# A change to a kernel

A Trainium2 kernel in raw Bass. Each change is traced through the code before it is run; then its result is given, and at the end why.

## The inputs

From the reference program:

~~~python
D_MODEL = 1024
BATCH = 1
SEQ = 256
DEPTH = 2
N_MIXERS = 4
N_MEM = 256
EPS = 1e-6
NEG = -1e30
D_FF = ((8 * D_MODEL // 3 + 255) // 256) * 256
POOL_WINDOWS = (2, 4, 8, 16)
POOL_GROUP = D_MODEL // len(POOL_WINDOWS)
NSA_HEADS = 16
NSA_KV_HEADS = 4
NSA_HEAD_DIM = D_MODEL // NSA_HEADS
NSA_CMP_BLOCK = 32
NSA_CMP_STRIDE = 16
NSA_SEL_BLOCK = 64
NSA_N_SELECT = 16
NSA_WINDOW = 512
NSA_CMP_HIDDEN = 4 * NSA_HEAD_DIM
NSA_Q_BLOCK = 64
NSA_KV_WIDTH = NSA_KV_HEADS * NSA_HEAD_DIM
NSA_FORCE = 1e4
NSA_IN_WIDTH = D_MODEL + 6 * NSA_KV_WIDTH + 3 * NSA_HEADS
GLA_HEADS = 4
GLA_DK = D_MODEL // 2 // GLA_HEADS
GLA_DV = D_MODEL // GLA_HEADS
GLA_GATE_RANK = 16
GLA_TAU = 16.0
GLA_CHUNK = 64
GLA_IN_WIDTH = 2 * GLA_HEADS * GLA_DK + 2 * GLA_HEADS * GLA_DV + GLA_GATE_RANK
CONV_WIDTH = 31
XATTN_HEADS = 4
XATTN_HEAD_DIM = D_MODEL // XATTN_HEADS
F32 = jnp.float32
DEPTH_2 = 1
HEAD_DIM = 64
DIFF_HEADS = 4
DIFF_V_DIM = 2 * HEAD_DIM
DSA_HEADS = 4
DSA_LATENT = 128
def setup_inputs(seed=0):
    out = dict(first_inputs(seed))
    for name, value in second_inputs(seed + 1).items():
        if name != "x":
            out[name + "_2"] = value
    return out
def setup_inputs(seed=0):
    import zlib
    import numpy as np
    out = dict(_drawn_inputs(seed))
    spreads = {}
    factors = {'ffn1_norm': 3.989,
     'mix_norm': 3.039,
     'xattn_norm': 8.0,
     'mem_norm': 8.0,
     'ffn2_norm': 5.268,
     'pool_b': 2.711,
     'norm_mix_2': 4.531,
     'gate_b_2': 8.0,
     'diff_lambda_2': 6.101,
     'diff_subln_2': 8.0,
     'dsa_kv_norm_2': 8.0,
     'norm_mlp_2': 3.582}
    for name, (base, spread) in spreads.items():
        noise = np.random.default_rng([zlib.crc32(name.encode()), seed]).standard_normal(out[name].shape)
        drawn = base * np.exp(spread * noise) if base else spread * noise
        out[name] = __import__('jax').numpy.asarray(drawn.astype(out[name].dtype))
    for name, factor in factors.items():
        out[name] = (out[name] * factor).astype(out[name].dtype)
    return out
~~~

## The kernel

This version passes the check below. Parts that the changes do not touch are left out, as marked.

~~~python
import math
from contextlib import ExitStack
import numpy as np
import concourse.bass as bass
from concourse import mybir
F32 = mybir.dt.float32
F32R = mybir.dt.float32r
ALU = mybir.AluOpType
ACT = mybir.ActivationFunctionType
AX = mybir.AxisListType.X
P = 128
D = 1024
S = 256
# ... lines 14 to 73 left out
def build(nc, A, out):
    ds = bass.ds
    with ExitStack() as ctx:
# ... lines 77 to 95 left out
        ps = ctx.enter_context(nc.psum_tensor("ps", [P, 8, 512], F32))
# ... lines 97 to 106 left out
        q_turned, q_kept, merged = (sem(n) for n in ("q_turned", "q_kept", "merged"))
# ... lines 108 to 112 left out
        pool_step, dve_step = sem("pool_step"), sem("dve_step")
# ... lines 114 to 130 left out
        branch_done, branch_kept, mask_row = sem("branch_done"), sem("branch_kept"), sem("mask_row")
# ... lines 132 to 172 left out
        bgate = area[:, 3072:9216].rearrange("p (t n) -> p t n", t=T)
# ... lines 174 to 209 left out
        def norm_banks(m):
            return (2, 3, 0, 1) if m in (4, 8, 9) else (0, 1, 2, 3)
# ... lines 212 to 242 left out
        def program(e):
            for l in L:
# ... lines 245 to 248 left out
                e.norm(5 * l + 2, turn=l > 0)
# ... lines 250 to 271 left out
            e.norm(13, turn=False, keep=True)
        @block.sync
        def _(sp):
# ... lines 275 to 305 left out
            class Sp:
                def norm(self, m, mem=False, turn=True, keep=False, modulate=False):
# ... lines 308 to 447 left out
        def _(pool):
# ... lines 449 to 478 left out
            class Pool:
                def norm(self, m, mem=False, turn=True, keep=False, modulate=False):
# ... lines 481 to 565 left out
                def wide_inputs(self):
                    enter()
                    for t in range(T):
                        spread(bgate[:, t, :], A["gate_b_2"][0], gate_b_in)
# ... lines 570 to 607 left out
        def _(act):
# ... lines 609 to 664 left out
            class Act:
                def norm(self, m, mem=False, turn=True, keep=False, modulate=False):
                    if fresh[0]:
                        stages.next()
                        fresh[0] = False
                        for t in range(T):
# ... lines 671 to 677 left out
                            if turn:
                                turned(norm_banks(m), (2 * t, 2 * t + 1))
# ... lines 680 to 946 left out
                def wide_inputs(self):
                    enter()
                    def evac(c, b):
# ... lines 950 to 960 left out
                        return act.activation(bgate[:, :, at], bgate[:, :, at], ACT.Sigmoid)
                    def rectify(c):
# ... lines 963 to 965 left out
                        for turn, (at, t) in enumerate(((2, 1), (5, 0))):
                            if c == at:
                                act.wait_ge(index_scored, turn + 1)
# ... lines 969 to 1135 left out
        def _(dve):
# ... lines 1137 to 1146 left out
            def step(ins):
                ins.then_inc(dve_step, 1)
                dve.wait_ge(dve_step, steps.next())
            def split_half(slot, part):
                if part == 0:
                    dve.wait_ge(hi_ready[slot], uses.next(slot))
                half = slice(1024 * part, 1024 * part + 1024)
                ins = dve.tensor_tensor(wlo[:, slot, half], raw[:, slot, half], whi[:, slot, half], ALU.subtract)
                if part:
                    ins.then_inc(lo_ready[slot], 1)
            def split(slot, n=None, doubled=False):
                if n is None:
                    n = uses.next(slot)
                dve.wait_ge(hi_ready[slot], n)
                if doubled:
                    hi, of = twice(slot)
                    lo = wlo[:, slot, :].rearrange("p (g a n) -> p g a n", a=2, n=64)
                else:
                    hi, of, lo = whi[:, slot, :], raw[:, slot, :], wlo[:, slot, :]
                dve.tensor_tensor(lo, of, hi, ALU.subtract).then_inc(lo_ready[slot], 1)
            def chunks(count, evac, doubled=(), after=None, within=None, inner=None):
                for c in range(count):
                    if c + 1 == count and within:
                        split(2 * (count % 2))
                        within[0]()
                        split(2 * (count % 2) + 1)
                        within[1]()
                    elif c + 1 == count:
                        next_slabs(2 * (count % 2))
                    if c + 1 < count:
                        for s in range(2):
                            split(2 * ((c + 1) % 2) + s, doubled=c + 1 in doubled)
                    if inner:
                        inner(c)
                    pair = 2 * (c % 2)
                    done.next(pair)
                    dve.wait_ge(consumed[pair + 1], done.next(pair + 1))
                    evac(c, half_of_banks(chunk_no.n)).then_inc(dve_evac, 1)
                    chunk_no.next()
                    if after:
                        after(c)
            def next_slabs(first=0):
                for s in range(first, first + 2):
                    split(s)
            def lower(b, dst_hi, dst_lo, src):
                dve.wait_ge(aT_hi_made, c_turned.next())
                dve.tensor_tensor(dst_lo, src, dst_hi, ALU.subtract).then_inc(aT_made, 1)
            def ada_rows(m, n, ks):
                acc = ada_acc(m, n)
                for k in ks:
                    w = raw[:, 3, 256 * k:256 * k + 256]
                    if k == 0:
                        if n == 0:
                            dve.wait_ge(cond_made, 1)
                        dve.wait_ge(ada_landed, 32 * (n + 1))
                        if n >= 4:
                            dve.wait_ge(ada_out[n % 4], 16 * (n // 4))
                        ins = dve.tensor_scalar(acc, w, condT[:, 0:1], None, ALU.mult)
                    else:
                        dve.wait_ge(ada_row, 7 * n + k)
                        ins = dve.scalar_tensor_tensor(out=acc, in0=w, scalar=condT[:, k:k + 1], in1=acc,
                                                       op0=ALU.mult, op1=ALU.add)
                    ins.then_inc(ada_used if k == KD - 1 else ada_row, 1)
            ada_sums = Count()
            halves, tails = Count(), Count()
            class Dve:
                rest = None
                def update_rest(self):
                    if self.rest:
                        self.rest()
                    self.rest = None
                def scale_gain(self, m):
                    dve.wait_ge(gain_in[m % 2], 16 * (m // 2 + 1))
                    dve.wait_ge(mod_kept, 8)
                    step(dve.scalar_tensor_tensor(out=gain[:, m % 2, :], in0=mod[:, 1024:2048], scalar=1.0,
                                                  in1=gain[:, m % 2, :], op0=ALU.add, op1=ALU.mult))
                def norm(self, m, mem=False, turn=True, keep=False, modulate=False):
                    if self.rest:
                        stages.next()
                    else:
                        enter()
                    self.norms = m
                    dve.wait_ge(gain_in[m % 2], 16 * (m // 2 + 1))
                    src = xn if mem else x
                    to = x if keep else xn
                    if modulate:
                        dve.wait_ge(mod_kept, 10)
                    for t in range(T):
                        if t:
                            self.update_rest()
                        if t and turn and m:
                            self.lower_rows(norm_banks(m), (0, 1))
                        self.weigh_tile(m, t, src, to, modulate)
                    if m == 0:
                        split(0)
                        self.lower_rows(range(4))
                    elif turn:
                        self.lower_rows(norm_banks(m), (2, 3))
                    leave()
                    if m == 0:
                        split(1)
                def weigh_tile(self, m, t, src, to, modulate=False):
                    dve.wait_ge(rstd_made, 2 * m + t + 1)
                    for c, done_with in enumerate((cols_normed, rows_normed)):
                        half = slice(512 * c, 512 * c + 512)
                        last = dve.scalar_tensor_tensor(out=to[:, t, half], in0=src[:, t, half], scalar=rstd[:, t:t + 1],
                                                        in1=gain[:, m % 2, half], op0=ALU.mult, op1=ALU.mult)
                        if modulate:
                            step(last)
                            last = dve.tensor_tensor(xn[:, t, half], xn[:, t, half], mod[:, half], ALU.add)
                        last.then_inc(done_with, 1)
                def rows(self, m, src):
                    self.norms = m
                    dve.wait_ge(gain_in[m % 2], 16 * (m // 2 + 1))
                    for t in range(T):
                        self.weigh_tile(m, t, src, xn)
                def lower_rows(self, banks, some=range(4)):
                    for b in some:
                        bank, t, k = banks[b], b // 2, 4 * (b % 2)
                        at = (slice(None), slice(k, k + 4), slice(t * P, (t + 1) * P))
                        lower(b, aT_hi[at], aT_lo[at], ps[:, bank, :].rearrange("p (k n) -> p k n", k=4))
                def kv(self, l):
                    enter()
                    def evac(c, b):
                        if c == 3:
                            self.lower_rows((2, 3, 6, 7))
                        if c < 2:
                            return dve.tensor_copy(kT[:, 4 * c + 2:4 * c + 4, :], ps[:, b + 1, :])
                        return dve.tensor_copy(vm[:, 1, 512 * (c - 2):512 * (c - 1)], ps[:, b + 1, :])
                    chunks(4, evac, after=lambda c: self.rows(5 * l + 1, x) if c == 1 else None)
                    leave()
                def ffn(self, w_in, w_out, mem=False, last=False):
                    enter()
                    rounds = FF // HI
                    ub, db, fb = list(uses.n), list(done.n), c_ffn.n
                    def gate_tile(i, t):
                        dve.wait_ge(silu_made, 2 * (fb + i) + t + 1)
                        dve.tensor_tensor(hs[:, t, HI:2 * HI], hs[:, t, 0:HI], ps[:, 4 + t, HI:2 * HI], ALU.mult)\
                           .then_inc(hid_made, 1)
                    def first_half(i):
                        gate_tile(i, 0)
                        gate_tile(i, 1)
                    def second_half(i):
                        dve.wait_ge(hT_hi_made, fb + i + 1)
                        dve.tensor_tensor(hT_lo[:, 0:2, :], ps[:, 6, :].rearrange("p (k n) -> p k n", k=2),
                                          hT_hi[:, 0:2, :], ALU.subtract).then_inc(hT_made, 1)
                    plain = 0
                    if ada_sums.n < 3 * ada_each:
                        plain = ada_each
                        for i in range(ada_each):
                            n = ada_sums.next() - 1
                            if mem and i == 0:
                                gate_tile(0, 0)
                                split(0, ub[0] + 1)
                                gate_tile(0, 1)
                            else:
                                split(0, ub[0] + i + 1)
                                first_half(i)
                            split(1, ub[1] + i + 1)
                            ada_rows(self.norms, n, range(3))
                            second_half(i)
                            split(2, ub[2] + i + 1)
                            ada_rows(self.norms, n, range(3, KD))
                    if mem:
                        self.rows(5, xn)
                    if last:
                        gate_tile(0, 0)
                        split(0, ub[0] + 1)
                        gate_tile(0, 1)
                        split(1, ub[1] + 1)
                        second_half(0)
                        split(2, ub[2] + 1)
                    for begin, end in ((1, 4), (4, rounds - 1)) if last else ((plain, rounds - 1),):
                        if last and begin == 4:
                            g = gain[:, 1, :]
# ... lines 1322 to 1324 left out
                            step(dve.scalar_tensor_tensor(out=g, in0=mod[:, 1024:2048], scalar=1.0, in1=g, op0=ALU.add, op1=ALU.mult))
                            step(dve.tensor_tensor(g, g, gain[:, 0, :], ALU.mult))
# ... lines 1327 to 1342 left out
                    if mem:
                        self.lower_rows((4, 5, 6, 7))
# ... lines 1345 to 1369 left out
                def head(self):
                    stages.next()
                    dve.wait_ge(mod_kept, 4)
                    for t in range(T):
                        dve.wait_ge(rstd_made, 20 + 2 * (t + 1))
                        for c, done_with in enumerate((cols_normed, rows_normed)):
                            half = slice(512 * c, 512 * c + 512)
                            step(dve.scalar_tensor_tensor(out=xn[:, t, half], in0=x[:, t, half], scalar=root_out[:, 2 * t + 1:2 * t + 2],
# ... lines 1378 to 1382 left out
                        self.lower_rows(range(4), (2 * t, 2 * t + 1))
# ... lines 1384 to 1387 left out
                def pool(self):
                    enter()
                    dve.wait_ge(mix_in, 48)
                    step(dve.tensor_tensor(pool_b, pool_b, pool_s, ALU.mult))
# ... lines 1392 to 1397 left out
                    def add(t):
                        y = xn[:, t, :].rearrange("p (c n) -> p c n", c=2)
                        step(dve.tensor_tensor(y, ps[:, 4 + 2 * t:6 + 2 * t, :], pool_s.rearrange("p (c n) -> p c n", c=2), ALU.mult))
# ... lines 1401 to 1426 left out
                def cross_weigh(self, u):
                    b = 2 * (u % 4)
                    dve.wait_ge(exped, units.n + u + 1)
                    step(dve.reciprocal(rec4[:, b:b + 1], den4[:, b:b + 1]))
# ... lines 1431 to 1447 left out
                def project(self, w, gated=False, part=None):
                    enter()
                    if gated:
                        self.lower_rows((2, 3, 6, 7), (0, 1))
                        split(1)
                        self.lower_rows((2, 3, 6, 7), (2, 3))
                        dve.wait_ge(ada_ready, 7)
                        dve.wait_ge(mod_kept, 6)
                    def add(c, t):
                        at, y = x[:, t, 512 * c:512 * c + 512], ps[:, banks[c] + t, :]
                        if gated:
                            step(dve.tensor_tensor(hs[:, t, :], y, out_gate[:, 512 * c:512 * c + 512], ALU.mult))
# ... lines 1460 to 1487 left out
                def nsa_inputs(self):
                    enter()
                    def evac(c, b):
# ... lines 1491 to 1493 left out
                        if c in (3, 4):
                            v = c - 3
                            if c == 3:
                                step(dve.tensor_copy(posT, ps[:, b + 2, 0:32]))
# ... lines 1498 to 1531 left out
                def nsa_attend(self):
# ... lines 1533 to 1544 left out
                    def weigh(u):
# ... lines 1546 to 1548 left out
                        step(dve.reciprocal(rec4[:, b:b + 2], den4[:, b:b + 2]))
# ... lines 1550 to 1560 left out
                    def centre_cmp():
                        mask = cst[:, C_CMP:C_CMP + 32].rearrange("p (t n) -> p t n", t=T)[:, :, 0:N_CMP]
                        dve.wait_ge(cmp_scored, 2)
                        for par in range(2):
                            scores = ps[:, 6 + par, 0:256].rearrange("p (t h n) -> p t h n", t=T, h=NSA_H // 2)[:, :, :, 0:N_CMP]
                            step(dve.tensor_tensor(cmpP[:, :, par::2, :], scores,
                                                   mask.unsqueeze(2).to_broadcast([P, T, NSA_H // 2, N_CMP]), ALU.add))
                        step(dve.tensor_reduce(cmp_max, cmpP, AX.X, ALU.max))
                        dve.tensor_tensor(cmpP, cmpP, cmp_max.unsqueeze(3).to_broadcast(every), ALU.subtract)\
                            .then_inc(cmp_centred, 1)
                    def weigh_cmp():
                        dve.wait_ge(cmp_exped, 1)
                        step(dve.tensor_reduce(cmp_rec, cmpP, AX.X, ALU.add))
                        step(dve.reciprocal(cmp_rec, cmp_rec))
                        step(dve.tensor_tensor(cmp_rec, cmp_rec, gates[:, :, 0::3], ALU.mult))
# ... lines 1576 to 1593 left out
                def wide_inputs(self):
                    enter()
                    def evac(c, b):
# ... lines 1597 to 1610 left out
                        at = bgate[:, :, 512 * max(c - 1, 0):512 * max(c - 1, 0) + 512]
                        return dve.tensor_tensor(at, at, ps[:, b:b + 2, :], ALU.add)
                    def choose(c):
                        if c == 1:
                            dve.wait_ge(lam_made, 1)
                            step(dve.tensor_tensor(neg_lam, lam2[:, 1:2], lam2[:, 0:1], ALU.subtract))
                            step(dve.tensor_scalar(neg_lam, neg_lam, -LAM_INIT, None, ALU.add))
# ... lines 1618 to 1622 left out
                        if c in (5, 8):
                            step(dve.tensor_scalar(sel[t], work[t].rearrange("p (k n) -> p k n", n=P), -2.0e38, NEG,
# ... lines 1625 to 1636 left out
                def index_sums(self, t):
                    w = P * (t + 1)
                    wk = work[t]
                    for h in (0, 4, 1, 5, 2, 6, 3, 7):
# ... lines 1641 to 1648 left out
                        if h < 7:
                            step(last)
                    last.then_inc(index_read, 1)
                    dve.wait_ge(index_read, 2 - t)
                    step(dve.tensor_tensor(wk, wk, cst[:, C_CAUSAL + S - w:C_CAUSAL + S], ALU.add))
                def index_top(self, t, rounds):
                    for _ in range(rounds):
                        step(dve.max(top8[t], work[t]))
                        step(dve.match_replace(work[t], top8[t], work[t], -BIG))
# ... lines 1658 to 1661 left out
                def diff(self):
# ... lines 1663 to 1674 left out
                    def weigh(u):
# ... lines 1676 to 1678 left out
                        step(dve.reciprocal(rec[:, b:b + 2], den[:, b:b + 2]))
                        step(dve.tensor_tensor(rec[:, b + 1:b + 2], rec[:, b + 1:b + 2], neg_lam, ALU.mult))
                        step(dve.tensor_scalar(p1, p1, rec[:, b + 1:b + 2], None, ALU.mult))
# ... lines 1682 to 1692 left out
                def sparse_inputs(self):
                    enter()
                    sq = xnf[:, 0:1024]
                    step(dve.tensor_tensor(sq, hsf, hsf, ALU.mult))
# ... lines 1697 to 1700 left out
                            return dve.tensor_copy(cv, ps[:, b:b + 2, P:P + 256])
                        if c == 1:
                            return dve.tensor_scalar(bqT[:, 2:4, :], ps[:, b + 1, :].rearrange("p (k n) -> p k n", k=2),
                                                     P ** -0.5, None, ALU.mult)
                        return dve.tensor_copy(ckT, ps[:, b + 1, :].rearrange("p (k n) -> p k n", k=2))
                    def norm_results(c):
                        if c == 0:
                            dve.wait_ge(powered, 1)
                            o8 = hsf.rearrange("p (u e) -> p u e", u=8)
                            step(dve.tensor_tensor(o8, o8, rstd8.unsqueeze(2).to_broadcast([P, 8, P]), ALU.mult))
                            dve.tensor_tensor(o8, o8, subln.unsqueeze(1).to_broadcast([P, 8, P]), ALU.mult)                               .then_inc(branch_kept, 1)
                            self.keep_bias(1)
                            dve.wait_ge(row_in, 48)
                            dve.wait_ge(powered, 2)
                            for t in range(T):
                                last = dve.scalar_tensor_tensor(out=kvn[:, t, :], in0=kvn[:, t, :], scalar=lat_rstd[:, t:t + 1],
                                                                in1=kv_gain, op0=ALU.mult, op1=ALU.mult)
                            last.then_inc(branch_kept, 1)
                        if c == 1:
                            dve.wait_ge(branch_done, 1)
                            dve.tensor_copy(yT[:, 2:4, :], ps[:, 3, :].rearrange("p (k n) -> p k n", k=2)).then_inc(yT_kept, 1)
                            self.keep_bias(2)
                    def keep_keys(c):
                        if c == 1:
                            dve.wait_ge(branch_kept, 3)
                            dve.tensor_copy(kvT, ps[:, half_of_banks(chunk_no.n + 1), 0:S]).then_inc(kvT_made, 1)
                    chunks(3, evac, after=norm_results, inner=keep_keys,
                           within=(lambda: [self.sparse_top(u) for u in range(4)],
                                   lambda: [self.sparse_weigh(u) for u in range(4)]))
                    leave()
                def sparse_top(self, u):
                    kind, h, t, w = sparse_unit(u)
                    dve.wait_ge(scored, units.n + u + 1)
                    if u >= 4:
                        dve.wait_ge(probs_turned, units.n + u - 3)
                    if kind == "moba":
                        b = moba_bias[:, h, S - w:S]
                    else:
                        dve.wait_ge(masked, t + 1)
                        b = dsa_bias[t][:, h, 0:w]
                    dve.tensor_tensor_reduce(Ps[u % 4][:, 0:w], ps[:, sparse_bank[u % 4], 0:w], b, -1.0, BIG, ALU.add, ALU.min,
                                             nmx[:, u % 4:u % 4 + 1]).then_inc(maxed, 1)
                def sparse_weigh(self, u):
                    w, b = sparse_unit(u)[3], u % 4
                    dve.wait_ge(exped, units.n + u + 1)
                    step(dve.reciprocal(rec[:, b:b + 1], den[:, b:b + 1]))
                    dve.tensor_scalar(Ps[b][:, 0:w], Ps[b][:, 0:w], rec[:, b:b + 1], None, ALU.mult).then_inc(weighed, 1)
                def sparse(self):
                    enter()
                    of_moba = half_of_banks(chunk_no.n - 1)
                    def out_lo(t):
                        at = (slice(None), slice(4, 6), slice(t * P, (t + 1) * P))
                        lower(0, aT_hi[at], aT_lo[at], ps[:, of_moba + 1, 0:256].rearrange("p (k q) -> p k q", k=2))
                    for u in range(4, 7):
                        self.sparse_top(u)
                    for u in range(4, 16):
                        self.sparse_weigh(u)
                        if u + 3 < 16:
                            self.sparse_top(u + 3)
                        if last_dsa(u - 4):
                            out_lo(sparse_unit(u - 4)[2])
                    dve.wait_ge(aT_hi_made, c_turned.next())
                    dve.tensor_tensor(aTf_lo[:, 0:1024], yTf[:, 0:1024], aTf_hi[:, 0:1024], ALU.subtract).then_inc(aT_made, 1)
                    units.next(16)
                    groups.next(8)
                    lower(0, aT_hi[:, 6:8, :], aT_lo[:, 6:8, :], ps[:, of_moba, :].rearrange("p (k q) -> p k q", k=2))
                    leave()
                def merge(self):
                    stages.next()
                    split(0)
                    split(1)
                    for s in range(4):
                        done.next(s)
                    for br in range(3):
                        dve.wait_ge(branch_done, 4 + br)
                        for t in range(T):
                            g = bgate[:, t, 1024 * br:1024 * br + 1024].rearrange("p (c n) -> p c n", c=2)
                            y = ps[:, 4 * (br % 2) + 2 * t:4 * (br % 2) + 2 * t + 2, :]
                            m = xn[:, t, :].rearrange("p (c n) -> p c n", c=2)
                            if br == 0:
                                last = dve.tensor_tensor(m, y, g, ALU.mult)
                                continue
                            last = dve.tensor_tensor(g, y, g, ALU.mult)
                        last.then_inc(branch_kept, 1)
                        if br:
                            dve.wait_ge(branch_kept, 3 + br + 1)
                            for t in range(T):
                                g = bgate[:, t, 1024 * br:1024 * br + 1024]
                                last = dve.tensor_tensor(xn[:, t, :], xn[:, t, :], g, ALU.add)
                                if br == 2:
                                    last.then_inc(merged, 1)
                            if br == 1:
                                step(last)
                    leave()
                    split(0)
                def mlp(self):
                    enter()
                    rounds = 8
                    ub, db, fb = list(uses.n), list(done.n), c_ffn.n
                    self.mlp_tile(0, 0, fb)
                    split(0, ub[0] + 1)
                    self.mlp_tile(0, 1, fb)
                    split(1, ub[1] + 1)
                    self.mlp_turned(0, fb)
                    split(2, ub[2] + 1)
                    split(3, ub[3] + 1)
                    with dve.Fori(1, rounds - 1) as i:
                        split(0, ub[0] + i + 1)
                        self.mlp_round(i, fb)
                        split(1, ub[1] + i + 1)
                        self.mlp_turned(i, fb)
                        split(2, ub[2] + i + 1)
                        split(3, ub[3] + i + 1)
                    for s in range(4):
                        uses.n[s] += rounds - 1
                    self.mlp_round(rounds - 1, fb)
                    split(0)
                    split(1)
                    hid = ps[:, 6:8, :].rearrange("p b (k n) -> p b k n", k=4)
                    dve.wait_ge(tail_hi, tails.next())
                    dve.tensor_tensor(hT_lo[:, :, 0:P], hid[:, 0], hT_hi[:, :, 0:P], ALU.subtract).then_inc(tail_made, 1)
                    dve.wait_ge(hT_hi_made, fb + rounds)
                    dve.tensor_tensor(hT_lo[:, :, P:S], hid[:, 1], hT_hi[:, :, P:S], ALU.subtract).then_inc(hT_made, 1)
                    for s in range(4):
                        done.n[s] += (rounds + 1, rounds + 1, rounds - 1, rounds - 1)[s]
                    def add(t):
                        y = xn[:, t, :]
                        step(dve.tensor_tensor(y.rearrange("p (c n) -> p c n", c=2), ps[:, 2 * t:2 * t + 2, :],
                                               out_gate.rearrange("p (c n) -> p c n", c=2), ALU.mult))
                        dve.tensor_tensor(x[:, t, :], x[:, t, :], y, ALU.add).then_inc(x_half, 1)
                    def add_second():
                        dve.wait_ge(consumed[1], done.n[1])
                        add(1)
                    dve.wait_ge(mod_kept, 12)
                    dve.wait_ge(half_done, halves.next())
                    add(0)
                    self.rest = add_second
                    leave()
                def mlp_tile(self, i, t, fb):
                    dve.wait_ge(silu_made, 2 * (fb + i) + t + 1)
                    dve.tensor_tensor(hs[:, t, :], hs[:, t, :], ps[:, 4 + t, :], ALU.mult).then_inc(hid_made, 1)
                def mlp_round(self, i, fb):
                    self.mlp_tile(i, 0, fb)
                    self.mlp_tile(i, 1, fb)
                def mlp_turned(self, i, fb):
                    dve.wait_ge(hT_hi_made, fb + i + 1)
                    dve.tensor_tensor(hT_lo[:, :, :], ps[:, 6:8, :].rearrange("p b (k n) -> p (b k) n", k=2), hT_hi[:, :, :],
                                      ALU.subtract).then_inc(hT_made, 1)
            program(Dve())
        @block.tensor
        def _(pe):
            stages, uses = Count(), Uses()
            c_turned, c_ffn = Count(), Count()
            units, groups, chunk_no, tails = Count(), Count(), Count(), Count()
            def enter():
                if stages.n:
                    pe.wait_ge(stage_act, stages.n)
                    pe.wait_ge(stage_dve, stages.n)
                stages.next()
            def parts(o, lh, ll, rh, rl, start, stop):
                pe.matmul(o, lh, rl, start=start, stop=False, skip_group_check=True)
                pe.matmul(o, ll, rh, start=False, stop=False, skip_group_check=True)
                return pe.matmul(o, lh, rh, start=False, stop=stop, skip_group_check=True)
            def chunk(pair, n, outs, ready=None, between=None, rows_from=None, half=None):
                before = chunk_no.next() - 2
                if before >= 0:
                    pe.wait_ge(act_evac, before)
                    pe.wait_ge(dve_evac, before)
                slabs = [uses.next(pair + s) for s in range(2)]
                for j, (kind, *a, o) in enumerate(outs):
                    for k in range(KD):
                        s, r = k // 4, k % 4
                        if between and (j, k) in between:
                            between[j, k]()
                        if j == 0 and r == 0:
                            pe.wait_ge(lo_ready[pair + s], slabs[s])
# ... lines 1877 to 1918 left out
            class Pe:
                later = None
                def turn_later(self):
                    if self.later:
                        self.later()
                    self.later = None
                def turn_first(self, normed, banks, sums=False):
# ... lines 1926 to 1932 left out
                    self.later = second
# ... lines 1934 to 1936 left out
                def norm(self, m, mem=False, turn=True, keep=False, modulate=False):
# ... lines 1938 to 1943 left out
                    if turn:
                        self.turn_first(2 * m, norm_banks(m), m == 12)
# ... lines 1946 to 1957 left out
                def ffn(self, w_in, w_out, mem=False, last=False):
# ... lines 1959 to 1962 left out
                    ahead = self.later is not None
                    def up_part(i, s, t, later=False):
# ... lines 1965 to 1967 left out
                        for r in range(4):
                            k = 4 * s + r
                            if later and r == 0:
# ... lines 1971 to 1990 left out
                    def turn(i):
# ... lines 1992 to 2015 left out
                    turn(0)
# ... lines 2017 to 2020 left out
                    turn(1)
                    with pe.Fori(2, rounds - 1) as i:
                        up(i)
                        down(i - 1)
                        turn(i)
# ... lines 2026 to 2102 left out
                def cross(self, l):
                    stages.next()
                    of_values = half_of_banks(chunk_no.n - 1)
                    def turn(u):
# ... lines 2107 to 2123 left out
                    for u in range(4):
                        turn(u)
# ... lines 2126 to 2131 left out
                    for u in range(4, 8):
                        turn(u)
# ... lines 2134 to 2138 left out
                def project(self, w, gated=False, part=None):
                    stages.next()
                    if gated:
                        pe.wait_ge(branch_kept, 5)
                        for n in range(4):
                            sum_parts(6 + n, 4 + n)
                        def turn_merged(t):
                            pe.wait_ge(merged, t + 1)
# ... lines 2147 to 2152 left out
                        self.later = second
# ... lines 2154 to 2204 left out
                def nsa_attend(self):
# ... lines 2206 to 2218 left out
                    def turn(u):
# ... lines 2220 to 2260 left out
                    for p in range(16):
                        if p + 2 < 16:
                            score_pair(p + 2)
                        turn(2 * p)
                        turn(2 * p + 1)
# ... lines 2266 to 2309 left out
                def diff(self):
# ... lines 2311 to 2329 left out
                    def turn(u):
# ... lines 2331 to 2339 left out
                    for u in range(8):
                        turn(u)
# ... lines 2342 to 2348 left out
                def sparse_inputs(self):
# ... lines 2350 to 2353 left out
                    def turn_results():
                        pe.wait_ge(branch_kept, 1)
# ... lines 2356 to 2360 left out
                    def turn_keys():
                        pe.wait_ge(act_evac, chunk_no.n - 1)
                        pe.wait_ge(dve_evac, chunk_no.n - 1)
                        pe.wait_ge(branch_kept, 2)
                        for t in range(T):
                            last = pe.transpose(ps[:, b, P * t:P * t + P], kvn[:, t, :], ident)
                        last.then_inc(branch_kept, 1)
# ... lines 2368 to 2389 left out
                def sparse(self):
                    stages.next()
                    mobas, dsas = Count(), Count()
                    of_moba = half_of_banks(chunk_no.n - 1)
                    def turn(u):
                        w = sparse_unit(u)[3]
                        if u >= 2:
                            pe.wait_ge(probs_kept, units.n + u - 1)
                        pe.wait_ge(weighed, units.n + u + 1)
                        for m in range(w // P):
                            last = pe.transpose(ps[:, 4 - of_moba + u % 2, P * m:P * m + P], Ps[u % 4][:, P * m:P * m + P], ident)
                        last.then_inc(probs_turned, 1)
                    def values(u):
                        kind, h, t, w = sparse_unit(u)
                        if kind == "dsa" and h < 3:
                            return
                        pe.wait_ge(probs_kept, units.n + u + 1)
                        if kind == "moba":
                            j = mobas.next() - 1
                            c = S * (h // 2) + P * t
                            for m in range(t + 1):
                                last = pe.matmul(ps[64 * (h % 2):64 * (h % 2) + 64, of_moba, c:c + P], cv[:, m, 64 * h:64 * h + 64],
                                                 moba_PT[j % 2][:, P * m:P * m + P], start=m == 0, stop=m == t)
                            last.then_inc(pv_done, 1)
                            return
                        if t:
                            pe.wait_ge(aT_made, c_turned.n + 1)
                        for m in range(t + 1):
                            last = pe.matmul(ps[:, of_moba + 1, :], kvn[:, m, :], PTd[:, :, m, :], start=m == 0, stop=m == t)
                        last.then_inc(lat_done, 1)
                    def expand():
                        pe.wait_ge(lat_kept, dsas.next())
                        for h in range(4):
                            last = pe.matmul(ps[64 * (h % 2):64 * (h % 2) + 64, of_moba + 1, P * (h // 2):P * (h // 2) + P],
                                             w_uv[:, h, :], o_lat[:, P * h:P * h + P], start=True, stop=True)
                        last.then_inc(branch_done, 1)
                    for u in range(16):
                        turn(u)
                        if u == 0:
                            pe.wait_ge(act_evac, chunk_no.n)
                            pe.wait_ge(dve_evac, chunk_no.n)
                        if u + 4 < 16:
                            self.sparse_score(u + 4)
                        if u:
                            values(u - 1)
                        if last_dsa(u - 2):
                            expand()
                    values(15)
                    units.next(16)
                    groups.next(8)
                def merge(self):
                    stages.next()
                    pe.wait_ge(maxed, units.n)
                    for br in range(3):
                        if br < 2:
                            pe.wait_ge(aT_made, c_turned.next((3, 1)[br]))
                        if br == 2:
                            pe.wait_ge(branch_kept, 4)
                        for s in ((2, 3), (0,), (1,))[br]:
                            pe.wait_ge(lo_ready[s], uses.next(s))
                        for c in range(2):
                            for t in range(T):
                                o, tok = ps[:, 4 * (br % 2) + 2 * t + c, :], slice(t * P, (t + 1) * P)
                                n = (4, 2, 2)[br]
                                for k in range(n):
                                    kk = (0, 4, 6)[br] + k
                                    s, at = (2 + c, 512 * k) if br == 0 else (br - 1, 1024 * k + 512 * c)
                                    last = parts(o, aT_hi[:, kk, tok], aT_lo[:, kk, tok], whi[:, s, at:at + 512],
                                                 wlo[:, s, at:at + 512], k == 0, k == n - 1)
                            if br == 0:
                                last.then_inc(consumed[2 + c], 1)
                        if br:
                            last.then_inc(consumed[br - 1], 1)
                        pe.drain().then_inc(branch_done, 1)
                def mlp(self):
                    stages.next()
                    rows_ready = c_turned.n - 4
                    rounds = 8
                    ub, fb = list(uses.n), c_ffn.n
                    ahead = self.later is not None
                    def up_part(i, s, t, later=False):
                        pe.wait_ge(lo_ready[s], ub[s] + i + 1)
                        h, lw = (w[:, s, :].rearrange("p (k n) -> p k n", k=4) for w in (whi, wlo))
                        tok = slice(t * P, (t + 1) * P)
                        for r in range(4):
                            k = 4 * s + r
                            if later and r == 0:
                                self.turn_later()
                            last = parts(ps[:, 4 + t, :], aT_hi[:, k, tok], aT_lo[:, k, tok], h[:, r, :],
                                         lw[:, r, :], k == 0, k == KD - 1)
                        if t:
                            last.then_inc(consumed[s], 1)
                        elif s:
                            last.then_inc(gate_half, 1)
                    def up(i):
                        for s, t in ((0, 0), (0, 1), (1, 0), (1, 1)):
                            up_part(i, s, t)
                    def up_first():
                        for s, t in ((0, 0), (1, 0), (0, 1), (1, 1)) if ahead else ((0, 0), (0, 1), (1, 0), (1, 1)):
                            pe.wait_ge(aT_made, rows_ready + 2 * t + s + 1)
                            up_part(0, s, t, s == 1 and t == 0)
                    def turn(i):
                        for t in range(T):
                            pe.wait_ge(hid_made, 2 * (fb + i) + t + 1)
                            for k in range(4):
                                c = S * (k % 2) + P * t
                                last = pe.transpose(ps[:, 6 + k // 2, c:c + P], hs[:, t, P * k:P * k + P], ident)
                        last.then_inc(hid_turned, 1)
                    def turn_tile(i, t):
                        pe.wait_ge(hid_made, 2 * (fb + i) + t + 1)
                        for k in range(4):
                            last = pe.transpose(ps[:, 6 + t, P * k:P * k + P], hs[:, t, P * k:P * k + P], ident)
                        return last
                    def down_part(t, s, k0, stop):
                        h, lw = (w[:, s, :].rearrange("p (k c n) -> p k c n", k=2, c=2) for w in (whi, wlo))
                        tok = slice(t * P, (t + 1) * P)
                        for c in range(2):
                            for k in range(2):
                                last = parts(ps[:, 2 * t + c, :], hT_hi[:, k0 + k, tok], hT_lo[:, k0 + k, tok],
                                             h[:, k, c, :], lw[:, k, c, :], False, stop and k0 + k == 3)
                        return last
                    def down(i):
                        pe.wait_ge(hT_made, fb + i + 1)
                        for s in range(2):
                            pe.wait_ge(lo_ready[2 + s], ub[2 + s] + i + 1)
                            down_part(0, 2 + s, 2 * s, False)
                            down_part(1, 2 + s, 2 * s, False).then_inc(consumed[2 + s], 1)
                    up_first()
                    for b in range(4):
                        pe.matmul(ps[:, b, :], zero[:, 0:P], zero[:, :], start=True, stop=False, skip_group_check=True)
                    pe.wait_ge(hid_made, 2 * fb + 1)
                    up_part(1, 0, 0)
                    pe.wait_ge(mod_kept, 12)
                    turn(0)
                    up_part(1, 0, 1)
                    up_part(1, 1, 0)
                    up_part(1, 1, 1)
                    down(0)
                    turn(1)
                    with pe.Fori(2, rounds - 1) as i:
                        up(i)
                        down(i - 1)
                        turn(i)
                    final = rounds - 1
                    up(final)
                    pe.wait_ge(hT_made, fb + final)
                    for s in range(2):
                        pe.wait_ge(lo_ready[2 + s], ub[2 + s] + final)
                        down_part(0, 2 + s, 2 * s, False)
                    turn_tile(final, 0).then_inc(tail_turned, 1)
                    for s in range(2):
                        down_part(1, 2 + s, 2 * s, False).then_inc(consumed[2 + s], 1)
                    turn_tile(final, 1).then_inc(hid_turned, 1)
                    pe.wait_ge(tail_made, tails.next())
                    for s in range(2):
                        pe.wait_ge(lo_ready[s], ub[s] + rounds + 1)
                        last = down_part(0, s, 2 * s, True)
                    last.then_inc(half_done, 1)
                    pe.wait_ge(hT_made, fb + rounds)
                    for s in range(2):
                        down_part(1, s, 2 * s, True).then_inc(consumed[s], 1)
            pe.wait_ge(const_in, 16)
            pe.wait_ge(zero_made, 1)
            program(Pe())
_NAMES = ["x", "mem", "ffn1_norm", "ffn1_w_in", "ffn1_w_out", "mix_norm", "xattn_norm", "mem_norm", "xattn_w_q",
          "xattn_w_kv", "xattn_w_o", "ffn2_norm", "ffn2_w_in", "ffn2_w_out", "pool_w", "pool_b", "pool_scale",
          "nsa_w_in", "nsa_cmp_pos", "nsa_cmp_w1", "nsa_cmp_w2", "nsa_w_o", "final_norm", "c_2", "rel_bias_2",
          "ada_w_2", "ada_b_2", "norm_mix_2", "w_in_2", "gate_b_2", "diff_lambda_2", "diff_subln_2",
          "dsa_kv_norm_2", "dsa_w_uv_2", "w_br_a_2", "w_br_b_2", "w_br_c_2", "w_o_2", "norm_mlp_2", "w_ff1_2",
          "w_ff2_2", "norm_final_2"]
# ... lines 2560 to 2570 left out
~~~

## The check

Each version is built for the chip and then run in the instruction-level simulator with its race detector on. The run must end, and the outputs must be finite and agree with the reference within bounds. A version can fail by a data race, a semaphore race, a deadlock, NaN or inf, wrong values, a read of memory that it has not written, or a refusal by the build. The simulator fills memory that was never written with NaN and refuses most reads of bytes that still belong to an earlier tile.

## Change 1, to the kernel above

~~~diff
--- before.py
+++ after.py
@@ -1781,16 +1781,17 @@
                                 last = dve.tensor_tensor(m, y, g, ALU.mult)
                                 continue
                             last = dve.tensor_tensor(g, y, g, ALU.mult)
-                        last.then_inc(branch_kept, 1)
-                        if br:
-                            dve.wait_ge(branch_kept, 3 + br + 1)
+                            if br == 2:
+                                step(last)
+                                dve.tensor_tensor(m, m, g, ALU.add).then_inc(merged, 1)
+                        if br < 2:
+                            last.then_inc(branch_kept, 1)
+                        if br == 1:
+                            dve.wait_ge(branch_kept, 5)
                             for t in range(T):
-                                g = bgate[:, t, 1024 * br:1024 * br + 1024]
+                                g = bgate[:, t, 1024:2048]
                                 last = dve.tensor_tensor(xn[:, t, :], xn[:, t, :], g, ALU.add)
-                                if br == 2:
-                                    last.then_inc(merged, 1)
-                            if br == 1:
-                                step(last)
+                            step(last)
                     leave()
                     split(0)
                 def mlp(self):
~~~

### Trace

1. The diff has three parts, all in Dve `merge`.
   - In the inner `for t` loop, when `br == 2`, the product into `g` is now stepped through `dve_step`. It is followed at once by `dve.tensor_tensor(m, m, g, ALU.add).then_inc(merged, 1)`. This touches `bgate` columns 2048:3072, `xn[:, t]`, PSUM banks 0 to 3, `dve_step` and `merged`.
   - `last.then_inc(branch_kept, 1)` now runs only for `br < 2`.
   - The second loop and its wait run only for `br == 1`, with the constants 5 and `1024:2048`, and `step(last)` stays there.

2. Operands of the new add. `m` is `xn[:, t, :]` and `g` is `bgate[:, t, 2048:3072]`, both viewed as `p (c n)` with c=2, so both are [128, 2, 512] in SBUF. The output is `m` itself at the same addresses. The old add used the flat views of the same bytes. The shapes agree and VectorE may read and write them.

3. Counts of `branch_kept`. Before `merge`, `norm_results` increments it twice on VectorE and `turn_keys` once on TensorE, which gives 3. Branch 0 makes 4 and branch 1 makes 5. The old branch 2 made 6, and the old wait in branch 2 was `3 + br + 1` = 6. That increment and that wait are both gone.
   The remaining printed waits from `merge` on are TensorE's `pe.wait_ge(branch_kept, 4)` in `merge` for `br == 2`, its `pe.wait_ge(branch_kept, 5)` in gated `project`, and VectorE's own 5. All three are reached. No printed wait asks for 6. Waits in omitted lines cannot be checked.

4. Branch 1 by hand. The t=0 and t=1 products read banks 4,5 and 6,7 and write `bgate` 1024:2048. The t=1 product raises `branch_kept` to 5. VectorE waits for 5, then adds `g` into `xn[:, 0]` and `xn[:, 1]`. The index `1024:2048` equals the old `1024 * 1 : 1024 * 1 + 1024`. `step(last)` holds VectorE until the t=1 add completes. The branch 0 product in `xn` is covered as well, since the value 5 includes the increment on branch 0's last product. Branch 1 is unchanged in effect.

5. Branch 2 on VectorE, read-after-write. The t=0 product goes through `step`, so its write to `g` is complete before the add reads it. The Trainium skill's VectorE page says the drain alone does not make a same-engine read-after-write safe, and here the semaphore is present. `xn[:, 0]` from branch 1 is complete through `step(last)`. For t=1 the same holds, and each instruction carries one increment. The arithmetic in SBUF is sound, and `merged` still ends at 2.

6. When does `merged` become 1, and what has been read from PSUM by then? `y` is `ps[:, 4 * (br % 2) + 2 * t : ... + 2, :]`. For br=2 this is banks 0,1 at t=0 and banks 2,3 at t=1.
   - Old order: product t=0 (banks 0,1), product t=1 (banks 2,3), `branch_kept` = 6, wait for 6, add t=0 with `merged` = 1, add t=1 with `merged` = 2. Every read of banks 0 to 3 was complete before `merged` reached 1.
   - New order: product t=0 (banks 0,1), step, add t=0 with `merged` = 1, product t=1 (banks 2,3), step, add t=1 with `merged` = 2.

   The read of banks 2,3 now comes after the increment that releases the first token tile.

7. Who uses `merged` = 1? In Pe `project`, `turn_merged(t)` begins with `pe.wait_ge(merged, t + 1)`, and at t=0 that is 1. Its transposes are in omitted lines, so their target banks are taken from the reader. Dve `project` calls `self.lower_rows((2, 3, 6, 7), (0, 1))`, and `lower_rows` uses `bank, t, k = banks[b], b // 2, 4 * (b % 2)`. For b=0 this is bank 2, t=0, k=0..3. For b=1 it is bank 3, t=0, k=4..7. For b=2,3 it is banks 6,7, t=1.
   So the turned rows of token tile 0 stand in banks 2 and 3, and TensorE must write them there once `merged` is 1.

8. Does anything else hold TensorE back until the t=1 product has read banks 2,3? Pe `project` opens with `stages.next()` and no stage wait. Its gated path waits for `branch_kept` 5, which is reached in branch 1, before branch 2's products. The `sum_parts(6 + n, 4 + n)` calls concern banks or counters released by that same 5. VectorE's `leave()` comes after the whole loop and is not waited on in the printed opening.
   The `dve_step` semaphore is waited on by VectorE in the printed lines. The old protection was the wait for `branch_kept` 6 ahead of the `merged` increments, and it was removed. No printed line replaces it.

9. The interleaving. VectorE completes add t=0 and raises `merged` to 1. It then starts product t=1, reading banks 2 and 3 over 1024 elements per partition. TensorE passes its wait and transposes `xn[:, 0]` columns into banks 2 and 3 across 128 partitions. The write and the read touch the same bytes with no semaphore between them.
   The Trainium skill's PSUM page says that TensorE writing and VectorE accessing one bank and quadrant at once is a collision that the chip does not arbitrate. Issue order on VectorE says nothing to TensorE here.

10. Other places. The second tile goes to banks 6,7 after `merged` 2, and branch 1 finished reading those banks before `branch_kept` 5 and its wait. Banks 0,1 are read by product t=0, which is stepped before `merged` 1, so output accumulation there would be ordered. Only banks 2,3 are exposed.

11. Weighing. No deadlock shows in the printed counts, and the values would be right if the t=1 product won. The unordered pair, the t=1 product's read of `ps[:, 2:4, :]` against the tile 0 transposes into banks 2 and 3, exists on every schedule, because no semaphore path joins them. A race detector is expected to report it before any wrong value reaches an output. The residual doubt is an unseen wait in the omitted lines of `turn_merged`. The forecast is a data race in PSUM.

Verdict before the run: it fails with a data race (chance of passing: 5 in 100).

### Result

The version failed with a data race.

~~~text
PsumBankConflict: PSUM bank conflict (core 0): PE WRITE(ps) and the earlier DVE READ(ps) both use PSUM bank 2, partitions 0-31, and nothing orders them: the earlier instruction is DVE instruction #1246 and engine PE is only synchronized with DVE instructions through #1245.
Prior Instruction I-5117 : DVE TensorTensor out=[dt.float32@area_set+8192:[[14000, 128], [1, 1024]]] in=[dt.float32@ps_set+1024:[[4096, 128], [1, 1024]], dt.float32@area_set+8192:[[14000, 128], [1, 1024]]] op=AluOpType.mult  update:S[dve_step]++1
Current Instruction I-11027 :  PE Matmult wait:S[merged]>=1 out=[dt.float32@ps_set+1024:[[4096, 128], [1, 128]]] in=[dt.float32@cst_set:[[546, 128], [1, 128]], dt.float32@xn_set:[[2048, 128], [1, 128]]] start_tensor_calc=True stop_tensor_calc=True is_transpose=True tile_size=(128, 128) tile_position=(0, 0) 
~~~

## Trying a fix

Steps 6 to 9 found it: #1246, I-5117, is the t=1 product (`ps_set+1024` is bank 2, `area_set+8192` is `bgate[:, 1, 2048:]`); #1245 is the tile 0 add; I-11027 waits `merged>=1`. That first increment must follow the product, so the product should carry it.

~~~diff
--- before.py
+++ after.py
@@ -1783,6 +1783,11 @@
                             last = dve.tensor_tensor(g, y, g, ALU.mult)
                             if br == 2:
-                                step(last)
-                                dve.tensor_tensor(m, m, g, ALU.add).then_inc(merged, 1)
+                                if t == 0:
+                                    step(last)
+                                    dve.tensor_tensor(m, m, g, ALU.add)
+                                else:
+                                    last.then_inc(merged, 1)
+                                    dve.wait_ge(merged, 1)
+                                    dve.tensor_tensor(m, m, g, ALU.add).then_inc(merged, 1)
                         if br < 2:
                             last.then_inc(branch_kept, 1)
~~~

With `merged` at 1, VectorE has finished the tile 0 add and read banks 2 and 3; branch 1 already relies on a later increment covering an earlier product. VectorE's own wait on `merged` protects the tile 1 add, whose increment follows that wait. The total stays 2, and each instruction carries at most one increment. The remaining risk is a left-out wait for `branch_kept` 6, which would deadlock, or a left-out use of `merged`. Chance of passing: 88 in 100.

The patched version passed the check.

The run bears out the cure: `merged` first rises with the tile 1 product, so both PSUM reads precede the transposes; the patched version was not run on a chip. The fused loop stays, without the sixth `branch_kept` increment. The added wait is needed before the tile 1 add. Given up is the release of tile 0 before that product. The feared left-out wait for `branch_kept` 6 did not block the run.

## Why change 1 failed

The PSUM page of the Trainium skill gives the rule: TensorE writing and VectorE reading one bank and quadrant at once is a collision that the hardware does not arbitrate. Before the change, `dve.wait_ge(branch_kept, 3 + br + 1)` stood between both products and any increment of `merged`. A chip would be exposed to error 1004 and wrong data when the two overlap, which is likely; not run.

The trace in hindsight. The forecast was right. Step 6 decided it, and step 7 placed the transposes from `lower_rows((2, 3, 6, 7), (0, 1))`. Step 7 inferred the target banks because most of the body of `turn_merged` is left out, and the message confirms bank 2; bank 3 stays an inference. Step 8 guessed that the `sum_parts` calls are released by `branch_kept` 5; the patched version passed, which agrees with that but does not prove it. Step 3 left open a wait for 6 in omitted lines; the patched version never reaches 6 and its run ended, so none blocked it. The doubt in step 11 about an unseen wait is settled by the message.

To carry over. When an add that signals a consumer is moved into a loop that still reads PSUM, list the banks that later trips read and check them against the banks the consumer writes once the first signal arrives.
